# Output-projection overlap in the last block: fill work of the final scan block's score stage, and the load order of the output weights

A Trainium2 kernel in Tile, reviewed for correctness before it was run.

## The reference

~~~python
import jax, jax.numpy as jnp
from jax import lax
import numpy as np
D_MODEL = 1024
BATCH = 1
SEQ = 4096
DEPTH = 1
CHUNK = 64
D_MIX = D_MODEL
D_POOL = D_MIX // 2
D_RWKV = D_MIX - D_POOL
POOL_WINDOWS = (2, 4, 8, 16)
N_POOL_GROUPS = len(POOL_WINDOWS)
POOL_GROUP = D_POOL // N_POOL_GROUPS
HEAD_SIZE = 64
N_RWKV_HEADS = D_RWKV // HEAD_SIZE
DECAY_LORA = 64
ICLR_LORA = 64
RWKV_SPLITS = (D_RWKV, DECAY_LORA, D_RWKV, D_RWKV, ICLR_LORA, D_RWKV)
D_RWKV_SEG = sum(RWKV_SPLITS)
N_IN = 2 * D_POOL + D_RWKV_SEG
NORM_EPS = 1e-6
GN_EPS = 64e-5
L2_EPS = 1e-12
kernel_name = "hybrid_pool_rwkv7_adaln_block"
def _rmsnorm(x, g):
    xf = x.astype(jnp.float32)
    y = xf * lax.rsqrt(jnp.mean(xf * xf, axis=-1, keepdims=True) + NORM_EPS)
    return (y * g.astype(jnp.float32)).astype(x.dtype)
def _multiscale_pool_diff(u):
    T = u.shape[1]
    cs = jnp.cumsum(u, axis=1)
    pos = jnp.arange(1, T + 1)
    outs = []
    for g, win in enumerate(POOL_WINDOWS):
        sl = slice(g * POOL_GROUP, (g + 1) * POOL_GROUP)
        csg = cs[..., sl]
        lagged = jnp.pad(csg, ((0, 0), (win, 0), (0, 0)))[:, :T]
        count = jnp.minimum(pos, win).astype(u.dtype)
        mean = (csg - lagged) / count[None, :, None]
        outs.append(mean - u[..., sl])
    return jnp.stack(outs, axis=2)
def _rwkv7_scan(r, decay, k, v, kk, a):
    B, T, H, N = r.shape
    xs = tuple(jnp.moveaxis(t, 1, 0) for t in (r, decay, k, v, -kk, kk * a))
    def step(S, inp):
        r_t, w_t, k_t, v_t, am_t, b_t = inp
        sa = jnp.einsum('bhij,bhj->bhi', S, am_t)
        S = (S * w_t[:, :, None, :]
             + sa[..., None] * b_t[:, :, None, :]
             + v_t[..., None] * k_t[:, :, None, :])
        y = jnp.einsum('bhij,bhj->bhi', S, r_t)
        return S, y
    S0 = jnp.zeros((B, H, N, N), jnp.float32)
    _, ys = lax.scan(step, S0, xs)
    return jnp.moveaxis(ys, 0, 1)
def setup_inputs(seed: int = 0) -> dict:
    key = jax.random.key(seed)
    ks = jax.random.split(key, 24)
    f32 = jnp.float32
    L = DEPTH
    nrm = lambda k, s: jax.random.normal(k, s, f32)
    return {
        "x": nrm(ks[0], (BATCH, SEQ, D_MODEL)),
        "c": nrm(ks[1], (BATCH, D_MODEL)),
        "w_ada": nrm(ks[2], (L, D_MODEL, 3 * D_MODEL)) * (0.5 * D_MODEL ** -0.5),
        "b_ada": nrm(ks[3], (L, 3 * D_MODEL)) * 0.01,
        "norm_g": 1.0 + 0.01 * nrm(ks[4], (L, D_MODEL)),
        "w_in": nrm(ks[5], (L, D_MODEL, N_IN)) * D_MODEL ** -0.5,
        "pool_w": nrm(ks[6], (L, N_POOL_GROUPS, POOL_GROUP, POOL_GROUP)) * POOL_GROUP ** -0.5,
        "pool_scale": 1.0 + 0.02 * nrm(ks[7], (L, D_POOL)),
        "mu_shift": jax.random.uniform(ks[8], (L, D_RWKV_SEG), f32),
        "w0": jax.random.uniform(ks[9], (L, D_RWKV), f32, minval=-6.0, maxval=0.0),
        "w_up": nrm(ks[10], (L, DECAY_LORA, D_RWKV)) * 0.1,
        "a0": nrm(ks[11], (L, D_RWKV)) * 0.1,
        "a_up": nrm(ks[12], (L, ICLR_LORA, D_RWKV)) * (0.5 * ICLR_LORA ** -0.5),
        "k_k": 0.85 + 0.02 * nrm(ks[13], (L, D_RWKV)),
        "k_a": 1.0 + 0.02 * nrm(ks[14], (L, D_RWKV)),
        "r_k": nrm(ks[15], (L, D_RWKV)) * 0.1,
        "ln_w": 1.0 + 0.02 * nrm(ks[16], (L, D_RWKV)),
        "ln_b": nrm(ks[17], (L, D_RWKV)) * 0.01,
        "w_out": nrm(ks[18], (L, D_MIX, D_MODEL)) * D_MIX ** -0.5,
        "final_g": 1.0 + 0.01 * nrm(ks[19], (D_MODEL,)),
    }
def reference(x, c, w_ada, b_ada, norm_g, w_in, pool_w, pool_scale, mu_shift, w0,
              w_up, a0, a_up, k_k, k_a, r_k, ln_w, ln_b, w_out, final_g):
    B, T, _ = x.shape
    H, N = N_RWKV_HEADS, HEAD_SIZE
    f32 = jnp.float32
    split_idx = list(np.cumsum(RWKV_SPLITS)[:-1])
    for l in range(DEPTH):
        mod = c @ w_ada[l] + b_ada[l]
        shift, scale, gate = jnp.split(mod, 3, axis=-1)
        h = _rmsnorm(x, norm_g[l]) * (1.0 + scale[:, None, :]) + shift[:, None, :]
        p = h @ w_in[l]
        pool_u = p[..., :D_POOL]
        pool_z = p[..., D_POOL:2 * D_POOL]
        seg = p[..., 2 * D_POOL:]
        diff = _multiscale_pool_diff(pool_u.astype(f32))
        y_pool = jnp.einsum('btgc,gcd->btgd', diff, pool_w[l].astype(f32))
        y_pool = y_pool.reshape(B, T, D_POOL) * pool_scale[l].astype(f32)
        y_pool = y_pool * jax.nn.silu(pool_z.astype(f32))
        seg = seg.astype(f32)
        prev = jnp.pad(seg, ((0, 0), (1, 0), (0, 0)))[:, :T]
        seg = seg + (prev - seg) * mu_shift[l].astype(f32)
        r, w_lo, k, v, a_lo, z = jnp.split(seg, split_idx, axis=-1)
        w_raw = w0[l] + jnp.tanh(w_lo) @ w_up[l].astype(f32)
        w_raw = -jax.nn.softplus(-w_raw) - 0.5
        decay = jnp.exp(-jnp.exp(w_raw))
        a = jax.nn.sigmoid(a0[l] + a_lo @ a_up[l].astype(f32))
        kk = (k * k_k[l]).reshape(B, T, H, N)
        kk = kk / jnp.maximum(jnp.linalg.norm(kk, axis=-1, keepdims=True), L2_EPS)
        k = k * (1.0 + (a - 1.0) * k_a[l])
        rh, kh, vh = (t.reshape(B, T, H, N) for t in (r, k, v))
        yh = _rwkv7_scan(rh, decay.reshape(B, T, H, N), kh, vh, kk,
                         a.reshape(B, T, H, N))
        mu = jnp.mean(yh, axis=-1, keepdims=True)
        var = jnp.mean(jnp.square(yh - mu), axis=-1, keepdims=True)
        yh = (yh - mu) * lax.rsqrt(var + GN_EPS)
        yh = yh * ln_w[l].reshape(H, N) + ln_b[l].reshape(H, N)
        bonus = jnp.sum(rh * kh * r_k[l].reshape(H, N), axis=-1, keepdims=True) * vh
        y_rwkv = (yh + bonus).reshape(B, T, D_RWKV) * jax.nn.silu(z)
        mix = jnp.concatenate([y_pool, y_rwkv], axis=-1).astype(x.dtype)
        out = mix @ w_out[l]
        x = x + gate[:, None, :] * out
    return _rmsnorm(x, final_g)
_first_inputs = setup_inputs
def setup_inputs(seed=0):
    import zlib
    import numpy as np
    out = dict(_first_inputs(seed))
    spreads = {}
    factors = {'b_ada': 5.366,
     'norm_g': 8.0,
     'pool_scale': 8.0,
     'a0': 5.537,
     'k_k': 3.919,
     'k_a': 4.291,
     'ln_w': 8.0,
     'ln_b': 8.0,
     'final_g': 5.699}
    for name, (base, spread) in spreads.items():
        noise = np.random.default_rng([zlib.crc32(name.encode()), seed]).standard_normal(out[name].shape)
        drawn = base * np.exp(spread * noise) if base else spread * noise
        out[name] = __import__('jax').numpy.asarray(drawn.astype(out[name].dtype))
    for name, factor in factors.items():
        out[name] = (out[name] * factor).astype(out[name].dtype)
    return out
_narrow_inputs = setup_inputs
def setup_inputs(seed=0):
    out = dict(_narrow_inputs(seed))
    wider = {'pool_scale': 12.0,
     'w0': 7.72,
     'w_up': 12.0,
     'k_k': 12.0,
     'ln_w': 12.0,
     'ln_b': 12.0,
     'final_g': 6.53}
    for name, times in wider.items():
        mean = out[name].mean()
        out[name] = (mean + times * (out[name] - mean)).astype(out[name].dtype)
    return out
_drawn_inputs = setup_inputs
def setup_inputs(seed=0):
    import zlib
    import numpy as np
    out = dict(_drawn_inputs(seed))
    spreads = {}
    factors = {'w0': 5.291, 'w_up': 8.0, 'k_k': 27.657, 'ln_w': 8.0, 'ln_b': 35.775}
    for name, (base, spread) in spreads.items():
        noise = np.random.default_rng([zlib.crc32(name.encode()), seed]).standard_normal(out[name].shape)
        drawn = base * np.exp(spread * noise) if base else spread * noise
        out[name] = __import__('jax').numpy.asarray(drawn.astype(out[name].dtype))
    for name, factor in factors.items():
        out[name] = (out[name] * factor).astype(out[name].dtype)
    return out
~~~

## The kernel before

This version passed the check below.

Parts that the change does not touch are left out, as marked.

~~~python
import itertools
import math
from contextlib import ExitStack
import concourse.bass as bass
import concourse.tile as tile
from concourse import mybir
from concourse.masks import make_identity
from concourse._compat import with_exitstack
F32 = mybir.dt.float32
F32R = mybir.dt.float32r
F16 = mybir.dt.float16
I32 = mybir.dt.int32
AF = mybir.ActivationFunctionType
ALU = mybir.AluOpType
AX = mybir.AxisListType
PSUM = bass.MemoryType.PSUM
DRAM = bass.MemoryType.DRAM
P = 128
D = 1024
KT = D // P
NPAIR = 4
NH = 8
HS = 64
C = 64
NM_POOL = 8
NM_RWKV = 17
HALO = 32
NORM_EPS = 1e-6
GN_EPS = 64e-5
L2_EPS = 1e-12
EXP_HALF = math.exp(-0.5)
WINDOWS = (2, 4, 8, 16)
V_BADA = 0
V_NG = 24
V_PS = 32
V_MU = 36
V_W0 = 53
V_A0 = 57
V_KK = 61
V_KA = 65
V_RK = 69
V_LNW = 73
V_LNB = 77
NV = 81
# ... lines 45 to 60 left out
):
    nc = tc.nc
    T = x.shape[0]
# ... lines 64 to 67 left out
    NCH = TB2 // C
    NI = NCH * NH
    FS, FE, FT, FQ, FA, FB, FY = 2, 2, 12, 4, 3, 2, 2
    FI = [4] * 16
    PF = 0.6
    PRI = 400
    V, A, G, PE, SP = nc.vector, nc.scalar, nc.gpsimd, nc.tensor, nc.sync
    cpool = ctx.enter_context(tc.tile_pool(name="cpool", bufs=1))
    dram = ctx.enter_context(tc.tile_pool(name="dram", bufs=1, space=DRAM))
    hT_hi = dram.tile([KT, P, HALO + T], F16, tag="hhi", name="hT_hi")
    hT_lo = dram.tile([KT, P, HALO + T], F16, tag="hlo", name="hT_lo")
    wo_d = [dram.tile([KT, P, D], F32, tag=f"wo{i}", name=f"wo_d{i}") for i in range(2)]
    mixp_d = [dram.tile([P, NPAIR, TB1], F32, tag=f"mp{i}", name=f"mixp{i}") for i in range(NB1)]
    mixr_d = [dram.tile([P, NPAIR, TB1], F32, tag=f"mr{i}", name=f"mixr{i}") for i in range(NB1)]
    ident = cpool.tile([P, P], F32, name="ident")
    make_identity(nc, ident)
    nhalf = cpool.tile([P, 16], F32, name="nhalf")
    G.memset(nhalf, -0.5)
    vec = cpool.tile([P, NV], F32, name="vec")
    SP.dma_start(vec, vecs)
    up = cpool.tile([P, 512], F32, name="up")
    SP.dma_start(up, lora_up)
    def pow2_scale(pool, psp, am, n, name):
        mx = pool.tile([P, 8], F32, tag="p2_mx", name=f"{name}_mx")
        for j0 in range(0, n, 4):
            m = min(4, n - j0)
            pt = psp.tile([P, 512], F32, tag="misc", name=f"{name}_t{j0}")
# ... lines 95 to 98 left out
        eb = pool.tile([P, 8], I32, tag="p2_eb", name=f"{name}_eb")
        V.tensor_scalar(eb[:, :n], mx[:, :n].bitcast(I32), 0x7F800000, None, op0=ALU.bitwise_and)
        si = cpool.tile([P, 2 * n], I32, tag=f"{name}_si", name=f"{name}_si")
# ... lines 102 to 108 left out
    w2pool = w2stack.enter_context(tc.tile_pool(name="w2pool", bufs=1))
    w2_hi, w2_lo = {}, {}
    x0 = [w2pool.tile([P, TB1], F32, tag=f"w2{'hl'[k % 2]}{13 + k // 2}", name=f"x0_{k}") for k in range(KT)]
    c1 = cpool.tile([P, NM_RWKV], F32, name="c1")
    c2 = cpool.tile([P, NM_RWKV], F32, name="c2")
    with ExitStack() as ph:
        st = ph.enter_context(tc.tile_pool(name="st", bufs=8))
        w1pool = ph.enter_context(tc.tile_pool(name="w1pool", bufs=1))
        sm = ph.enter_context(tc.tile_pool(name="sm1", bufs=2))
        wk = ph.enter_context(tc.tile_pool(name="wk1", bufs=2))
        psm = ph.enter_context(tc.tile_pool(name="psm1", bufs=2, space=PSUM))
        psp = ph.enter_context(tc.tile_pool(name="psp1", bufs=5, space=PSUM))
        ones = w1pool.tile([P, P], F32, name="ones")
        G.memset(ones, 1.0)
        cb = w1pool.tile([P, D], F32, name="cb")
        crow = w1pool.tile([P, D], F32, tag="junk", name="crow")
        SP.dma_start(crow[0:1], c)
        for j in range(2):
            pt = psm.tile([P, 512], F32, tag="misc", name=f"cb{j}")
            PE.matmul(pt, ones[0:1, :], crow[0:1, j * 512 : j * 512 + 512], start=True, stop=True)
            A.copy(cb[:, j * 512 : j * 512 + 512], pt)
        mod = w1pool.tile([P, 24], F32, name="mod")
        order = list(range(8, 16)) + list(range(0, 8)) + list(range(16, 24))
        junk = w1pool.tile([P, D], F32, tag="junk", name="junk")
        def ada(j):
            wt = st.tile([P, D], F32, tag="st", name=f"wada{j}")
# ... lines 135 to 139 left out
        w1_hi = [w1pool.tile([P, KT, P], F16, tag=f"w1h{m}", name=f"w1h{m}") for m in range(NM_POOL)]
        w1_lo = [w1pool.tile([P, KT, P], F16, tag=f"w1l{m}", name=f"w1l{m}") for m in range(NM_POOL)]
        ez = w1pool.tile([P, 4], F32, name="ez")
        eu = w1pool.tile([P, 4], F32, name="eu")
        def prep_group(raws, his, los, name):
            n = len(raws)
            am = sm.tile([P, 8], F32, tag="am", name=f"{name}_am")
# ... lines 147 to 152 left out
        def load_x(b, j):
            xt = st.tile([P, D], F32, tag="st", name=f"xt{b}_{j}")
            SP.dma_start(xt, x[b * TB1 + j * P : b * TB1 + (j + 1) * P, :])
            return xt
        def row_scale(b, ss):
            V.tensor_scalar(ss, ss, 1.0 / D, NORM_EPS, op0=ALU.mult, op1=ALU.add)
            rs = sm.tile([P, 4], F32, tag="rs", name=f"rs{b}")
            G.tensor_tensor(rs, ss, nhalf[:, :4], op=ALU.pow)
            pr = psm.tile([P, 512], F32, tag="misc", name=f"pr{b}")
            for j in range(4):
                PE.transpose(pr[:, j * P : (j + 1) * P], rs[:, j : j + 1].to_broadcast([P, P]), ident)
            rb = wk.tile([P, 512], F32, tag="rb", name=f"rb{b}")
            A.copy(rb, pr)
            return rb
        def rms(b, xs):
            ss = sm.tile([P, 4], F32, tag="ss", name=f"ss{b}")
# ... lines 169 to 172 left out
        def hidden(b, rb, k):
            t0 = b * TB1
            hi = wk.tile([P, 512], F16, tag="hi", name=f"hi{b}_{k}", bufs=11)
            lo = wk.tile([P, 512], F16, tag="lo", name=f"lo{b}_{k}", bufs=11)
# ... lines 177 to 182 left out
            else:
                xk = wk.tile([P, 512], F32, tag="xk", name=f"xk{b}_{k}", bufs=5)
# ... lines 185 to 192 left out
        def load_z(q):
            zr[q] = []
            for g in (2 * q, 2 * q + 1):
                raw = st.tile([P, KT, P], F32, tag="st", name=f"wz{g}")
# ... lines 197 to 204 left out
        def load_u(q):
            ur[q] = []
            for g in (2 * q, 2 * q + 1):
                wu = st.tile([P, D], F32, tag="st", name=f"wuT{g}")
                SP.dma_start(wu, w_uT[g])
                ur[q].append(wu)
        def prep_u(q):
            raws = []
            for g in (2 * q, 2 * q + 1):
                wu = ur[q][g - 2 * q]
                raw = st.tile([P, KT, P], F32, tag="st", name=f"wu{g}")
                for k2 in range(2):
                    pt = psm.tile([P, 512], F32, tag="misc", name=f"wup{g}_{k2}")
# ... lines 218 to 229 left out
        def load_x0(k):
            SP.dma_start(x0[k], xT[k * P : (k + 1) * P, 0:TB1])
            sq = wk.tile([P, TB1], F32, tag="tz", name=f"sq{k}", bufs=4)
            A.activation(sq, x0[k], AF.Square)
            if k == 0:
                pm.append(psm.tile([P, TB1], F32, tag="misc", name="pm"))
            PE.matmul(pm[0], ones, sq, start=(k == 0), stop=(k == KT - 1))
        def rms0():
            sb = wk.tile([P, TB1], F32, tag="tz", name="sb", bufs=4)
            A.copy(sb, pm[0])
            pt = psm.tile([P, 512], F32, tag="misc", name="sbt")
            for j in range(4):
                PE.transpose(pt[:, j * P : (j + 1) * P], sb[:, j * P : (j + 1) * P], ident)
            ss = sm.tile([P, 4], F32, tag="ss", name="ss0")
# ... lines 244 to 246 left out
        pw = w1pool.tile([P, 4, P], F32, name="pw")
        def load_pw():
            SP.dma_start(pw, pool_w)
        shift_s = w1pool.tile([P, KT], F32, name="shift_s")
        gs_s = w1pool.tile([P, KT], F32, name="gs_s")
        hb = w1pool.tile([P, 2], F32, name="hb")
# ... lines 253 to 292 left out
        def prep_w2(g):
            ms = [0, 1, 2, 3, 4] if g == 0 else list(range(4 * g + 1, 4 * g + 5))
            rs = []
            for m in ms:
                raw = st.tile([P, KT, P], F32, tag="st", name=f"w2raw{m}")
                SP.dma_start(raw, w_in[NM_POOL + m])
                rs.append(raw)
                w2_hi[m] = w2pool.tile([P, KT, P], F16, tag=f"w2h{m}", name=f"w2h{m}")
                w2_lo[m] = w2pool.tile([P, KT, P], F16, tag=f"w2l{m}", name=f"w2l{m}")
# ... lines 302 to 304 left out
            iw = sm.tile([P, 5], F32, tag="iw", name=f"iw{g}")
# ... lines 306 to 309 left out
        def prep_gate():
# ... lines 311 to 313 left out
            grow = gate["row"] = w1pool.tile([P, D], F32, tag="junk", name="grow")
            for k2 in range(2):
                pt = psm.tile([P, 512], F32, tag="misc", name=f"gr{k2}")
# ... lines 317 to 320 left out
        def prep_wo(k):
            wt = st.tile([P, D], F32, tag="st", name=f"wo{k}")
            SP.dma_start(wt, w_out[k])
            V.tensor_mul(wt, wt, gate["row"])
            hi = st.tile([P, D], F32R, tag="st", name=f"woh{k}")
            A.copy(hi, wt)
            SP.dma_start(wo_d[0][k], hi.bitcast(F32))
            lo = st.tile([P, D], F32R, tag="st", name=f"wol{k}")
            V.tensor_sub(lo, wt, hi.bitcast(F32))
            SP.dma_start(wo_d[1][k], lo.bitcast(F32))
        zh = w1pool.tile([P, KT, HALO], F16, name="zh")
# ... lines 332 to 334 left out
        rc = w1pool.tile([P, 16], F32, name="rc")
        for t in range(16):
            G.memset(rc[:, t : t + 1], 1.0 / (t + 1))
        rcg = w1pool.tile([P, 4, 16], F32, name="rcg")
        for g, win in enumerate(WINDOWS):
            V.tensor_scalar_max(rcg[:, g, :], rc, 1.0 / win)
        halo = w1pool.tile([P, 4, 16], F32, name="halo")
        G.memset(halo, 0.0)
        def proj(b, hs, ms):
            pps = [psp.tile([P, 512], F32, tag="pp", name=f"pp{b}_{m}") for m in ms]
            for k, (hi, lo) in enumerate(hs):
                for m, pp in zip(ms, pps):
                    PE.matmul(pp, w1_hi[m][:, k, :], hi, start=(k == 0), stop=False)
                    PE.matmul(pp, w1_hi[m][:, k, :], lo, start=False, stop=False)
                    PE.matmul(pp, w1_lo[m][:, k, :], hi, start=False, stop=(k == KT - 1))
            return pps
        def gated(b, g, pz):
            tz = wk.tile([P, 512], F32, tag="tz", name=f"tz{b}_{g}", bufs=4)
# ... lines 353 to 355 left out
        def pooled(b, g, pu, tz):
            win = WINDOWS[g]
            up = wk.tile([P, 528], F32, tag="up", name=f"up{b}_{g}")
# ... lines 359 to 362 left out
            while sh < win:
                nlo = 16 - (win - 2 * sh) if 2 * sh < win else 16
                nx = wk.tile([P, 528], F32, tag=f"sum{sh % 3}", name=f"sum{b}_{g}_{sh}", bufs=1)
                V.tensor_add(nx[:, nlo:528], cur[:, nlo:528], cur[:, nlo - sh : 528 - sh])
                cur, sh = nx, 2 * sh
            df = wk.tile([P, 512], F32, tag="df", name=f"df{b}_{g}")
# ... lines 369 to 379 left out
        NA = 3
        for b in range(NB1):
# ... lines 382 to 404 left out
            if b + 1 < NB1:
                hs = nh + [hidden(b + 1, rb, k) for k in range(NA, KT)]
    with ExitStack() as ph:
        k2c = ph.enter_context(tc.tile_pool(name="k2c", bufs=1))
        hp = ph.enter_context(tc.tile_pool(name="hp", bufs=3))
        wk = ph.enter_context(tc.tile_pool(name="wk2", bufs=1))
        sm = ph.enter_context(tc.tile_pool(name="sm2", bufs=2))
        blk = ph.enter_context(tc.tile_pool(name="blk", bufs=1))
        ps_pj = ph.enter_context(tc.tile_pool(name="ps_pj", bufs=3, space=PSUM))
        ps_sc = ph.enter_context(tc.tile_pool(name="ps_sc", bufs=2, space=PSUM))
        ps_x = ph.enter_context(tc.tile_pool(name="ps_x", bufs=2, space=PSUM))
        ps_s = ph.enter_context(tc.tile_pool(name="ps_s", bufs=1, space=PSUM))
        bones = k2c.tile([P, P], F32, name="bones")
        cmat = k2c.tile([P, P], F32, name="cmat")
# ... lines 419 to 422 left out
        hsel = k2c.tile([P, 32], F32, name="hsel")
# ... lines 424 to 426 left out
        ssb = k2c.tile([P, TB2], F32, name="ssb")
        mask = k2c.tile([P, P], F32, name="mask")
        G.memset(mask, 1.0)
        for pb in range(2):
            for fb in range(2):
                mv = mask[64 * pb : 64 * pb + 64, 64 * fb : 64 * fb + 64]
                G.affine_select(
                    out=mv, in_=mv, pattern=[[1, 64]],
                    compare_op=ALU.is_gt if fb == 0 else ALU.is_ge,
                    fill=0.0, base=0, channel_multiplier=-1,
                )
        rst = k2c.tile([P, TB2], F32, name="rst")
# ... lines 439 to 441 left out
        pv = k2c.tile([P, 9, 4], F32, name="pv")
# ... lines 443 to 449 left out
        NPT = 2
        Ppad = [k2c.tile([P, NCH, C + 1], F32, name=f"Ppad{j}") for j in range(NPT)]
        for t_ in Ppad:
            G.memset(t_[:, :, 0:1], 1.0)
        one = k2c.tile([P, 1], F32, name="one")
        G.memset(one, 1.0)
        S = k2c.tile([P, NPAIR, HS], F32, name="S")
        G.memset(S, 0.0)
        cexp = -EXP_HALF * 0.5
        def front(b, f):
# ... lines 460 to 462 left out
            for q in range(2):
                for hx, tag, src in ((hh, "hh", hT_hi), (hl, "hl", hT_lo)):
                    ht = hp.tile([P, 4, TB2 + 1], F16, tag=tag, name=f"{tag}{b}_{q}")
                    SP.dma_start(ht, src[4 * q : 4 * q + 4, :, a0_:a1_].rearrange("k p t -> p k t"))
                    hx += [ht[:, k, :] for k in range(4)]
            def seg(m, name, bufs=2):
                pp = ps_pj.tile([P, TB2 + 1], F32, tag="pj", name=f"pj{b}_{m}")
                for k in range(KT):
                    if k:
                        yield
                    unpin(PE.matmul(pp, w2_hi[m][:, k, :], hh[k], start=(k == 0), stop=False))
                    PE.matmul(pp, w2_hi[m][:, k, :], hl[k], start=False, stop=False)
                    PE.matmul(pp, w2_lo[m][:, k, :], hh[k], start=False, stop=(k == KT - 1))
                sg = wk.tile([P, TB2], F32, tag=name, name=f"{name}{b}_{m}", bufs=bufs)
                A.activation(sg, pp[:, 1:], AF.Identity, bias=0.0, scale=c1[:, m : m + 1])
                V.scalar_tensor_tensor(sg, pp[:, :TB2], c2[:, m : m + 1], sg, op0=ALU.mult, op1=ALU.add)
                return sg
            AR = blk.tile([P, NPAIR, NCH, 2, C], F32, tag="AR", name=f"AR{b}", bufs=2)
            bon = blk.tile([P, NPAIR, TB2], F32, tag="bon", name=f"bon{b}", bufs=2)
            szt = blk.tile([P, NPAIR, TB2], F32, tag="szt", name=f"szt{b}", bufs=2)
            pc = blk.tile([P, NPAIR, NCH], F32, tag="pc", name=f"pc{b}", bufs=2)
            UV = blk.tile([P, NCH, 512], F32, tag="UV", name=f"UV{b}", bufs=2)
# ... lines 485 to 491 left out
            for p in range(NPAIR):
                kS = yield from seg(1 + 4 * p, "kS")
                sq = wk.tile([P, TB2], F32, tag=f"sq{p}", name=f"sq{b}_{p}")
# ... lines 495 to 499 left out
                pl, pa = (ps_pj.tile([P, TB2], F32, tag="pj", name=f"{n}{b}_{p}") for n in ("pl", "pa"))
                PE.matmul(pl, up[0:64, ps_], lo[0:64], start=True, stop=True)
                PE.matmul(pa, up[64:128, ps_], lo[64:128], start=True, stop=True)
                tw = wk.tile([P, TB2], F32, tag="tw", name=f"tw{b}_{p}")
                A.activation(tw, pl, AF.Tanh, bias=pv[:, HW0, p : p + 1], scale=0.5)
                ta = wk.tile([P, TB2], F32, tag="ta", name=f"ta{b}_{p}")
                A.activation(ta, pa, AF.Tanh, bias=pv[:, HA0, p : p + 1], scale=0.5)
                A.activation(tw, tw, AF.Identity, bias=one, scale=1.0)
                L = wk.tile([P, TB2], F32, tag="L", name=f"L{b}_{p}")
# ... lines 509 to 511 left out
                Pi = wk.tile([P, TB2], F32, tag="Pi", name=f"Pi{b}_{p}")
# ... lines 513 to 517 left out
                if p == 0:
                    BK = f["BK"] = blk.tile([P, NPAIR, NCH, 2, C], F32, tag="BK", name=f"BK{b}")
                tb = wk.tile([P, TB2], F32, tag="L", name=f"tb{b}_{p}")
# ... lines 521 to 530 left out
                rk = wk.tile([P, TB2], F32, tag="rk", name=f"rk{b}_{p}")
# ... lines 532 to 534 left out
                tz = wk.tile([P, TB2], F32, tag="L", name=f"tz{b}_{p}")
                A.activation(tz, zS, AF.Tanh, bias=0.0, scale=0.5)
                V.scalar_tensor_tensor(szt[:, p, :], tz, 1.0, zS, op0=ALU.add, op1=ALU.mult)
                def cent(p=p, vS=vS):
                    vps = ps_pj.tile([P, 4, P], F32, tag="pj", name=f"vps{b}_{p}")
# ... lines 540 to 550 left out
                def late(p=p, rk=rk, vS=vS):
                    pb = ps_pj.tile([P, TB2], F32, tag="pj", name=f"pb{b}_{p}")
# ... lines 553 to 559 left out
        def scores(b, f, fill):
            AR, BK = f["AR"], f["BK"]
            d2 = sm.tile([64, NI], F32, tag="d2", name=f"d2_{b}")
            d2T = sm.tile([P, 32], F32, tag="d2T", name=f"d2T{b}")
            sc = blk.tile([P, NI, P], F32, tag="sc", name=f"sc{b}")
            BT = blk.tile([P, NCH, 512], F32, tag="BT", name=f"BT{b}")
            for ch in range(NCH):
                pts = [pool.tile([P, 512], F32, tag=tg, name=f"scp{b}_{ch}_{tg}") for pool, tg in ((ps_sc, "sc"), (ps_x, "px"))]
# ... lines 568 to 576 left out
                for hq in range(2):
# ... lines 578 to 581 left out
                    )
                fill(FS + 1)
                if ch == 2:
                    pt = ps_sc.tile([P, 512], F32, tag="sc", name=f"d2p{b}")
# ... lines 586 to 594 left out
                if ch in (0, 3):
                    f["todo"].pop(0)()
                fill(FS)
                if ch % 2 == 0:
                    run(gns[0], 1)
            f["sc"], f["BT"], f["d2T"] = sc, BT, d2T
        def inverse(b, f, fill):
            fi = iter(FI)
            sc, d2T = f["sc"], f["d2T"]
            MT = f["UV"][0:64].rearrange("q c (h t) -> q (c h) t", h=NH)
            Ab = blk.tile([P, 32, 32], F32, tag="Ab", name=f"Ab{b}")
            W = blk.tile([P, 16, 32], F32, tag="W", name=f"W{b}")
            with tc.high_priority(offset=PRI):
                for kb in range(2):
                    o = 32 * kb
                    V.transpose(Ab[o : o + 32], sc[o : o + 32, :, o : o + 32].rearrange("s i t -> s t i"))
                V.tensor_mul(Ab[0:64], Ab[0:64], d2T[0:64].unsqueeze(2).to_broadcast([64, 32, 32]))
                A.copy(Ab[64:128], Ab[0:64])
                for g in range(2):
                    V.tensor_copy(W[64 * g : 64 * g + 64], Ab[0:64].rearrange("q (t g) s -> q t g s", g=2)[:, :, g, :])
            fill(next(fi))
            BK, BT = f["BK"], f["BT"]
            for ch in range(NCH):
                pt = ps_sc.tile([P, 512], F32, tag="sc", name=f"btp{b}_{ch}")
                for p in range(NPAIR):
                    PE.transpose(pt[:, p * P : (p + 1) * P], BK[:, p, ch].rearrange("q a t -> q (a t)"), ident)
                A.copy(BT[:, ch, :], pt)
                fill(FE)
            for k in range(30, 0, -1):
                r0 = (k + 1) // 2
                n = 16 - r0
                tmp = blk.tile([P, 16, 32], F32, tag="Wt", name=f"Wt{b}_{k}")
                with tc.high_priority(offset=PRI):
                    V.tensor_mul(
                        tmp[:, :n, :k],
                        W[:, r0:, k : k + 1].to_broadcast([P, n, k]),
                        Ab[:, k : k + 1, :k].to_broadcast([P, n, k]),
                    )
                    V.tensor_add(W[:, r0:, :k], W[:, r0:, :k], tmp[:, :n, :k])
                if k % 2 == 0:
                    fill(next(fi))
            Wf = W.rearrange("q t c -> q (t c)")
            MQ = blk.tile([P, NI, 32], F32, tag="Ab", name=f"MQ{b}")
            with tc.high_priority(offset=PRI):
                for kb in range(2):
                    for g in range(2):
                        q0 = 64 * g + 32 * kb
                        o = Wf[q0 : q0 + 32, g : g + 1]
                        G.memset(bass.AP(tensor=o.tensor, offset=o.offset, ap=[list(o.ap)[0], [34, 16]]), 1.0)
                V.tensor_mul(W, W, d2T.unsqueeze(1).to_broadcast([P, 16, 32]))
                for g in range(2):
                    V.transpose(MT[:, :, 0:32].rearrange("c i (t g) -> c g t i", g=2)[:, g], W[64 * g : 64 * g + 64])
                V.transpose(MQ[0:32], MT[0:32, :, 0:32])
                A.copy(MT[32:64, :, 32:64], MT[32:64, :, 0:32])
                G.memset(MT[32:64, :, 0:32], 0.0)
            fill(FT)
            f["px"] = [ps_x.tile([P, 512], F32, tag="px", name=f"px{b}_{hf}") for hf in range(2)]
            run(lead(b, f, 0))
            pt = ps_sc.tile([P, 512], F32, tag="sc", name=f"qp{b}")
            for j in range(8):
                for q in range(4):
                    i = 8 * q + j
                    PE.matmul(pt[32 * q : 32 * q + 32, j * 32 : (j + 1) * 32], sc[0:32, i, 32:64], MQ[0:32, i, :], start=True, stop=True)
            for q in range(4):
                A.copy(MQ[32:64, 8 * q : 8 * q + 8, :], pt[32 * q : 32 * q + 32, 0:256].rearrange("t (i c) -> t i c", c=32))
            fill(FQ)
            pt = ps_sc.tile([P, 512], F32, tag="sc", name=f"m21p{b}")
            for j in range(8):
                for q in range(4):
                    i = 8 * q + j
                    PE.matmul(pt[32 * q : 32 * q + 32, j * 32 : (j + 1) * 32], MQ[32:64, i, :], MT[32:64, i, 32:64], start=True, stop=True)
            for q in range(4):
                A.copy(MT[0:32, 8 * q : 8 * q + 8, 32:64], pt[32 * q : 32 * q + 32, 0:256].rearrange("c (i t) -> c i t", t=32))
        pin = [False]
        def ordered(mm):
            pin[0] = True
            return tc.keep_in_program_order(mm)
        def unpin(mm):
            if pin[0]:
                tc.keep_in_program_order(mm)
                pin[0] = False
        def lead(b, f, ch):
            UV, sc, (pe, po) = f["UV"], f["sc"], f["px"]
            par = 256 * (ch % 2)
            for p in range(NPAIR):
                for hf, px in ((0, pe), (1, po)):
                    h, o = 2 * p + hf, 64 * hf
                    ordered(PE.matmul(
                        px[o : o + 64, par + p * HS : par + (p + 1) * HS], sc[64:128, ch * NH + h, 0:64],
                        UV[64:128, ch, h * HS : (h + 1) * HS], start=(p == 0), stop=False, skip_group_check=True,
                    ))
                yield
        def chain(b, f, fill):
            AR, UV, sc, BT, pc = f["AR"], f["UV"], f["sc"], f["BT"], f["pc"]
            MT = UV[0:64].rearrange("q c (h t) -> q (c h) t", h=NH)
            pe, po = f["px"]
            uo = 4 * HS
            for ch in range(NCH):
                par = 256 * (ch % 2)
                psn = ps_s.tile([P, 512], F32, tag="psn", name=f"psn{b}_{ch}")
                if ch % 2 == 0:
                    y = blk.tile([P, 512], F32, tag="y", name=f"y{b}_{ch}", bufs=3)
                yv = y[64 * (ch % 2) : 64 * (ch % 2) + 64].rearrange("q (j f e) -> q j f e", f=2, e=HS)
                uv = UV[0:64, ch, :].rearrange("q (j f e) -> q j f e", f=2, e=HS)
                for p in range(NPAIR):
                    cs = slice(par + p * HS, par + (p + 1) * HS)
                    for ar in range(2):
                        for hf, px in ((0, pe), (1, po)):
                            o, ro = 64 * hf, 64 * (hf ^ ar)
                            ordered(PE.matmul(
                                px[ro : ro + 64, cs], AR[o : o + 64, p, ch, ar, :], S[o : o + 64, p, :],
                                start=(p == 0 and ar == 1), stop=(ar == 0), skip_group_check=True,
                            ))
                xa = blk.tile([64, 2, 256], F32, tag="W", name=f"xa{b}_{ch}")
                for hf, px in ((0, pe), (1, po)):
                    with tc.high_priority(offset=PRI):
                        A.copy(xa[:, hf, :], px[64 * hf : 64 * hf + 64, par : par + 256])
                fill(FA)
                nl = lead(b, f, ch + 1) if ch + 1 < NCH else iter(())
                for p in range(NPAIR):
                    for hf in range(2):
                        ordered(PE.matmul(
                            psn[64 * hf : 64 * hf + 64, uo + p * HS : uo + (p + 1) * HS],
                            MT[:, ch * NH + 2 * p + hf, :], xa[:, hf, p * HS : (p + 1) * HS],
                            start=True, stop=True, skip_group_check=True,
                        ))
                    run(nl, 1)
                for hf in range(2):
                    with tc.high_priority(offset=PRI):
                        A.copy(uv[:, :, hf], psn[64 * hf : 64 * hf + 64, uo:].rearrange("q (j e) -> q j e", e=HS))
                run(gns[0], 1)
                Sd = blk.tile([P, NPAIR, HS], F32, tag="Wt", name=f"Sd{b}_{ch}")
                V.tensor_mul(Sd, S, pc[:, :, ch : ch + 1].to_broadcast([P, NPAIR, HS]))
                fill(FB)
                for h in range(NH):
                    o, e = 64 * (h % 2), slice(h * HS, (h + 1) * HS)
                    ordered(PE.matmul(
                        psn[o : o + 64, (h // 2) * HS : (h // 2 + 1) * HS], BT[:, ch, e], UV[:, ch, e],
                        start=True, stop=True, skip_group_check=True,
                    ))
                with tc.high_priority(offset=PRI):
                    for p in range(NPAIR):
                        V.scalar_tensor_tensor(
                            S[:, p, :], psn[:, p * HS : (p + 1) * HS], pc[:, p, ch : ch + 1], Sd[:, p, :], op0=ALU.mult, op1=ALU.add,
                        )
                for h in range(NH):
                    hf, o = h % 2, 64 * (1 - h % 2)
                    ordered(PE.matmul(
                        (pe, po)[hf][o : o + 64, par + (h // 2) * HS : par + (h // 2 + 1) * HS],
                        sc[:, ch * NH + h, 64:128], UV[:, ch, h * HS : (h + 1) * HS],
                        start=False, stop=True, skip_group_check=True,
                    ))
                for hf, px in ((0, pe), (1, po)):
                    o = 64 * (1 - hf)
                    A.copy(yv[:, :, hf], px[o : o + 64, par : par + 256].rearrange("q (j e) -> q j e", e=HS))
                run(gns[0])
                if ch % 2 == 1:
                    gns[0] = gn(b, f, ch // 2, y)
                    run(gns[0], 1)
                fill(FY)
        def gn(b, f, j, y):
            bon, szt = f["bon"], f["szt"]
            ysq = blk.tile([P, 512], F32, tag="y", name=f"ysq{b}_{j}", bufs=3)
            A.activation(ysq, y, AF.Square)
            var = sm.tile([P, NH], F32, tag="var", name=f"var{b}_{j}")
            V.tensor_reduce(var, ysq.rearrange("q (h j) -> q h j", h=NH), axis=AX.X, op=ALU.add)
            V.tensor_scalar(var, var, 1.0 / HS, GN_EPS, op0=ALU.mult, op1=ALU.add)
            rstd = sm.tile([P, NH], F32, tag="rstd", name=f"rstd{b}_{j}")
            G.tensor_tensor(rstd, var, nhalf[:, :NH], op=ALU.pow)
            yield
            V.tensor_mul(
                y.rearrange("q (h j) -> q h j", h=NH), y.rearrange("q (h j) -> q h j", h=NH),
                rstd.unsqueeze(2).to_broadcast([P, NH, HS]),
            )
            yield
            gn_out(b, f, j, y)
        def gn_out(b, f, j, y):
            bon, szt = f["bon"], f["szt"]
            pt = ps_sc.tile([P, 512], F32, tag="sc", name=f"ytp{b}_{j}")
            mx = blk.tile([P, NPAIR, P], F32, tag="y", name=f"mx{b}_{j}", bufs=3)
            for p in range(NPAIR):
                PE.transpose(pt[:, p * P : (p + 1) * P], y[:, p * P : (p + 1) * P], ident)
            for p in range(NPAIR):
                A.activation(mx[:, p, :], pt[:, p * P : (p + 1) * P], AF.Identity, bias=pv[:, HLB, p : p + 1], scale=pv[:, HLW, p : p + 1])
            V.tensor_add(mx, mx, bon[:, :, j * P : (j + 1) * P])
            V.tensor_mul(mx, mx, szt[:, :, j * P : (j + 1) * P])
            t0 = b * TB2 + j * P
            SP.dma_start(mixr_d[t0 // TB1][:, :, t0 % TB1 : t0 % TB1 + P], mx)
        wo = [[[None, None] for _ in range(KT)] for _ in range(2)] + [[]]
        def load_wo():
            i = 0
            for k in range(KT):
                for part in range(2):
                    for n in range(2):
                        tg = f"w2{'hl'[i % 2]}{i // 2}"
                        wt = w2pool.tile([P, 512], F32R, tag=tg, name=f"wo{part}_{k}_{n}")
                        SP.dma_start(wt.bitcast(F32), wo_d[part][k, :, 512 * n : 512 * n + 512])
                        wo[part][k][n] = wt
                        i += 1
            for n in range(2):
                fg = w2pool.tile([P, 512], F32, tag=f"w2{'hl'[n]}{NM_RWKV - 1}", name=f"fg{n}")
                SP.dma_start(fg, final_g[:, 512 * n : 512 * n + 512].to_broadcast([P, 512]))
                wo[2].append(fg)
        def run(g, n=100000):
            for _ in range(n):
                if next(g, run) is run:
                    return
        def project(b):
            bd, o = b * TB2 // TB1, b * TB2 % TB1
            if b % 2 == 0:
                mh = blk.tile([P, KT, TB2], F32R, tag="AR", name=f"mh{b}", bufs=2)
                ml = blk.tile([P, KT, TB2], F32R, tag="UV", name=f"ml{b}", bufs=2)
            else:
                mh = blk.tile([P, KT, TB2], F32R, tag="BK", name=f"mh{b}")
                ml = [wk.tile([P, TB2], F32R, tag=n, name=f"ml{b}_{n}{i}", bufs=2) for i in range(2) for n in ("kS", "rS", "vS", "zS")]
            for q, src in enumerate((mixp_d, mixr_d)):
                ks = slice(4 * q, 4 * q + 4)
                mk = blk.tile([P, 4, TB2], F32, tag=("bon", "szt")[q], name=f"mk{b}_{q}", bufs=2)
                SP.dma_start(mk, src[bd][:, :, o : o + TB2])
                A.copy(mh[:, ks, :], mk)
                if b % 2 == 0:
                    V.tensor_sub(ml[:, ks, :], mk, mh[:, ks, :].bitcast(F32))
                else:
                    for k in range(4 * q, 4 * q + 4):
                        V.tensor_sub(ml[k], mk[:, k - 4 * q], mh[:, k, :].bitcast(F32))
            for j in range(TB2 // P):
                t0 = b * TB2 + j * P
                xt = [hp.tile([P, 512], F32, tag=("hh", "hl")[n], name=f"x3_{b}_{j}_{n}") for n in range(2)]
                ss = sm.tile([P, 2], F32, tag="ss3", name=f"ss3_{b}_{j}")
                ts_ = slice(j * P, (j + 1) * P)
                for n in range(2):
                    ns = slice(512 * n, 512 * n + 512)
                    SP.dma_start(xt[n], x[t0 : t0 + P, ns])
                    po = ps_pj.tile([P, 512], F32, tag="pj", name=f"po{b}_{j}_{n}")
                    for k in range(KT):
                        unpin(PE.matmul(po, mh[:, k, ts_], wo[0][k][n], start=(k == 0), stop=False))
                        PE.matmul(po, mh[:, k, ts_], wo[1][k][n], start=False, stop=False)
                        PE.matmul(po, (ml[:, k] if b % 2 == 0 else ml[k])[:, ts_], wo[0][k][n], start=False, stop=(k == KT - 1))
                        yield
                    V.tensor_add(xt[n], po, xt[n])
                    sq = blk.tile([P, 512], F32, tag="Ab", name=f"sq3_{b}_{j}_{n}")
                    A.activation(sq, xt[n], AF.Square, accum_out=ss[:, n : n + 1])
                rs = sm.tile([P, 1], F32, tag="rs3", name=f"rs3_{b}_{j}")
                V.tensor_add(rs, ss[:, 0:1], ss[:, 1:2])
                V.tensor_scalar(rs, rs, 1.0 / D, NORM_EPS, op0=ALU.mult, op1=ALU.add)
                G.tensor_tensor(rs, rs, nhalf[:, :1], op=ALU.pow)
                for n in range(2):
                    V.scalar_tensor_tensor(xt[n], xt[n], rs, wo[2][n], op0=ALU.mult, op1=ALU.mult)
                    SP.dma_start(out[t0 : t0 + P, 512 * n : 512 * n + 512], xt[n])
        gns = [iter(())]
        fs = {0: {}}
        run(front(0, fs[0]))
        for b in range(NB2):
            f = fs[b]
            nf = fs[b + 1] = {}
            gf = front(b + 1, nf) if b + 1 < NB2 else iter(())
            fill = lambda n, gf=gf: run(gf, n)
            scores(b, f, fill)
            if b == NB2 - 1:
                gp = itertools.chain(*(project(q) for q in range(NB2)))
                fill = lambda n: run(gp, math.ceil(n * PF))
            inverse(b, f, fill)
            chain(b, f, fill)
            run(gf)
            if b + 2 == NB2 or NB2 == 1:
                load_wo()
        run(gns[0])
        run(gp)
    w2stack.close()
_INS = ["x", "xT", "c", "w_ada", "vecs", "w_in", "w_uT", "pool_w", "lora_up", "w_out", "final_g"]
def _layout(inputs):
    import numpy as np
    g = {k: np.asarray(v) for k, v in inputs.items()}
    x = np.ascontiguousarray(g["x"][0])
    cols = lambda a: np.reshape(a, (-1, P)).T
    w = g["w_in"][0]
    mu = g["mu_shift"][0]
    dp = 512
    base = 2 * dp
    r0, wl0, k0, v0, al0, z0 = 0, 512, 576, 1088, 1600, 1664
    lora_cols = np.concatenate([np.arange(wl0, wl0 + 64), np.arange(al0, al0 + 64)])
    order = [lora_cols]
    for p in range(NPAIR):
        for o in (k0, r0, v0, z0):
            order.append(np.arange(o + p * P, o + (p + 1) * P))
    tiles = [np.arange(m * P, (m + 1) * P) for m in range(NM_POOL)] + [base + o for o in order]
    w_t = np.stack([w[:, t].reshape(KT, P, P).transpose(1, 0, 2) for t in tiles])
    vecs = np.concatenate(
        [cols(g["b_ada"][0]), cols(g["norm_g"][0]), cols(g["pool_scale"][0])]
        + [mu[o][:, None] for o in order]
        + [cols(g[n][0]) for n in ("w0", "a0", "k_k", "k_a", "r_k", "ln_w", "ln_b")],
        axis=1,
    )
    return {
        "x": x,
        "xT": x.T,
        "c": g["c"],
        "w_ada": g["w_ada"][0].T,
        "vecs": vecs,
        "w_in": w_t,
        "w_uT": w[:, :dp].T.reshape(4, P, D),
        "pool_w": g["pool_w"][0].transpose(1, 0, 2),
        "lora_up": np.concatenate([g["w_up"][0], g["a_up"][0]], axis=0),
        "w_out": g["w_out"][0].reshape(KT, P, D),
        "final_g": g["final_g"].reshape(1, D),
    }
def kernel(**inputs):
    import numpy as _np
    import concourse.bacc as _bacc
    import concourse.tile as _tile
    from concourse import mybir as _mybir
    from concourse.bass_utils import run_bass_kernel_spmd as _run
    laid = _layout(inputs)
    T = laid["x"].shape[0]
    nc = _bacc.Bacc("TRN2", target_bir_lowering=False, num_devices=1)
    arrays, args = {}, []
    for name in _INS:
        a = _np.ascontiguousarray(laid[name])
        arrays[f"in_{name}_dram"] = a
        args.append(nc.dram_tensor(f"in_{name}_dram", a.shape, _mybir.dt.from_np(a.dtype), kind="ExternalInput").ap())
    args.append(nc.dram_tensor("out_0_dram", (T, D), F32, kind="ExternalOutput").ap())
    with _tile.TileContext(nc) as tc:
        kernel_body(tc, *args)
    r = _run(nc, [arrays], core_ids=[0])
    return r.results[0]["out_0_dram"].reshape(1, T, D)
~~~

## The change

In the last scan block there is no next front stage to interleave, so the score stage had nothing to fill its gaps. The change builds the projection generator before `scores`, so projection matmuls also run there and less work is left for the tail. `load_wo` now loads all weight pieces of output half `n=0` before those of `n=1`, because a projection tile consumes every `k` of one half first.

~~~diff
--- before.py
+++ after.py
@@ -782,11 +782,11 @@
             SP.dma_start(mixr_d[t0 // TB1][:, :, t0 % TB1 : t0 % TB1 + P], mx)
         wo = [[[None, None] for _ in range(KT)] for _ in range(2)] + [[]]
         def load_wo():
             i = 0
-            for k in range(KT):
-                for part in range(2):
-                    for n in range(2):
+            for n in range(2):
+                for k in range(KT):
+                    for part in range(2):
                         tg = f"w2{'hl'[i % 2]}{i // 2}"
                         wt = w2pool.tile([P, 512], F32R, tag=tg, name=f"wo{part}_{k}_{n}")
                         SP.dma_start(wt.bitcast(F32), wo_d[part][k, :, 512 * n : 512 * n + 512])
                         wo[part][k][n] = wt
@@ -848,12 +848,12 @@
             f = fs[b]
             nf = fs[b + 1] = {}
             gf = front(b + 1, nf) if b + 1 < NB2 else iter(())
             fill = lambda n, gf=gf: run(gf, n)
-            scores(b, f, fill)
             if b == NB2 - 1:
                 gp = itertools.chain(*(project(q) for q in range(NB2)))
                 fill = lambda n: run(gp, math.ceil(n * PF))
+            scores(b, f, fill)
             inverse(b, f, fill)
             chain(b, f, fill)
             run(gf)
             if b + 2 == NB2 or NB2 == 1:
~~~

## The check

The check is the build for the chip, then a run in the instruction-level simulator with its race detector on. The run must end, and the outputs must be finite and agree with the reference within bounds. The ways it can end:

A. it passes
B. a data race: two accesses to the same memory (SBUF, PSUM or DRAM) that nothing orders, a PSUM bank conflict among them
C. a semaphore race: a wait that different increments can meet, or an increment or clear that is not ordered with a wait and can change what the wait sees
D. deadlock or hang: instructions wait on each other for ever, whether the build finds the cycle, the simulator stops, or the run times out
E. NaN or inf turns up in an output or on the way
F. wrong values: finite, but they differ from the reference by more than the check allows
G. a read of memory that was never written or still holds another tile's data, or an access out of bounds
H. the build refuses the kernel: no space, an operand or instruction that the hardware rules do not allow, or a check of the builder such as low-precision accumulation
I. the chip stops the program with an error

## The review, before the run

Sizes: `d2T` has 32 columns, so `NI`=32, `NCH`=4 and `TB2`=256. With T=4096, `NB2`=16, and one `project` yields 2·2·8=32 times.

**Run-ahead.** With `PF`=0.6, the visible fills in `scores(15)` give 4·(2+2)=16 steps. `inverse` gives 16·3+4·2+8+3=67, and `chain` gives 4·(2+2+2)=24. The total is 107 of 512, which ends inside `project(3)`. The mix data of block 15 are read only by `project(15)`, under the final `run(gp)` and after `run(gns[0])`. No DRAM read is traced ahead of its write.

**Weights.** `load_wo` is traced at `b + 2 == NB2`, before block 15. The counter `i` still covers 0..31, so the tags are w2h0..w2l15, each once, 2048 bytes against 2048. `wo[part][k][n] = wt` is indexed by the loop names, so only the tag of each piece moves. The loads wait for the release of `front(15)`'s weights, and that front is fully traced by `run(gf)`.

**`bon` / `szt` (2 slots), the least trusted place.** `project(0)` now writes `mk` in `scores(15)` at ch=0. `gn_out(14,1)` still reads `bon14` and `szt14`, and it is traced at ch=2 by `run(gns[0], 1)`. A tile's release depends on all its accessors, so the `mk` DMA waits for `gn_out(14,1)`.
- That function needs an `sc` PSUM slot after `d2p`, a `y` slot and unpinned transposes. None of these needs the projection.
- The earlier version already had such an inversion. `sq3_0_0_0` (tag `Ab`, one slot) was traced at step 9, before the `k` loop that still reads `Ab15`.

**`pj` PSUM (3 banks).** The order becomes po000, the `todo` tile at ch=0, po001, then the `todo` tile at ch=3. po000 waits for `mk`, hence for `gn_out(14,1)`. In the printed lines nothing shows that to wait for the deferred `cent`/`late` work, which feeds `UV15` and `bon15`. Likely no cycle.

**`Ab` (1 slot).** `sq3_0_0_0` (step 9, ch=2) now precedes `Ab15`. It needs only `project(0)`'s first tile, which is independent of `inverse(15)`. Seven more squares, up to `sq3_1_1_1` at step 65, lie between `Ab15` and `MQ15`.
- They need `BK15` released by the BT transposes, and `hh`/`hl` slots released by earlier squares and stores.
- Nothing among them waits on `MQ15`. This costs time and closes no cycle.

**`AR`, `UV`, `BK`, `kS`..`zS`.**
- `mh0` and `ml0` take the slots of `AR14` and `UV14`, whose last readers are in `chain(14)`.
- `project(1)` begins at step 33. The last BK transpose is traced before step 27.
- `project(2)` reuses the slots of `mh0` and `ml0`.
- `project(3)` starts at step 97 (ch=2) and reuses `project(1)`'s buffers.

**Pinned PE order.** `unpin` places the first projection matmul after an `ordered` one into the pinned sequence. In `chain(15)` the pinned steps are 84, 86, ..., 106, and steps 98 onward now belong to `project(3)`. Their inputs are `mk3` after `mk2`, `mh3` after `mh1`, and a `pj` bank freed by `V.tensor_add(xt[n], po, xt[n])`. None waits on a later step of `chain(15)`. If the pin is still set from `chain(14)`, the first projection matmul must precede `lead(15,0)`, on which it does not depend.

**PSUM groups.** Each `po` owns a whole bank with its own start and stop, so no other group's start clears its bits. GpSimd touches only SBUF in `rs`.

**Numerics.** Each `po` sums the same terms in the same `k` order, so values should not change. No dtype, shape or access pattern changes. Races on reused slots are closed by Tile's releases.

**Left open.** The omitted lines of `scores` could hold another fill. That would move the step counts, but the dependencies above would still run one way.

Chances: A 91%, B 1%, C 1%, D 4%, E 0.5%, F 1%, G 1%, H 0.5%, I 0%.

Forecast: A

## The result

The version deadlocked.

~~~text
DeadlockException: Deadlock detected!
Tile mk0_1_22541 (needed by I-22542, InstDMACopy from kernel.py::813) is waiting for a slot of tag 'szt' of pool 'blk' (bufs=2); all of that tag's slots are held by szt14_20057, szt15_21267.
Tile mk0_0_22537 (needed by I-22538, InstDMACopy from kernel.py::813) is waiting for a slot of tag 'bon' of pool 'blk' (bufs=2); all of that tag's slots are held by bon14_20056, bon15_21266.
Tile x3_1_1_0_22924 (needed by I-22927, InstDMACopy from kernel.py::827) is waiting for a slot of tag 'hh' of pool 'hp' (bufs=3); all of that tag's slots are held by x3_0_0_0_22545, x3_0_1_0_22694, x3_1_0_0_22819.
Tile x3_1_1_1_22925 (needed by I-22968, InstDMACopy from kernel.py::827) is waiting for a slot of tag 'hl' of pool 'hp' (bufs=3); all of that tag's slots are held by x3_0_0_1_22546, x3_0_1_1_22695, x3_1_0_1_22820.
If the tiles on a line above must be live at the same time, raise bufs= for their tag or give some of them another tag.
  line 916, in kernel: with _tile.TileContext(nc) as tc:
~~~

## The repair

A later version passed the same check. Against the failing version:

~~~diff
--- before.py
+++ after.py
@@ -846,18 +846,19 @@
         run(front(0, fs[0]))
         for b in range(NB2):
             f = fs[b]
             nf = fs[b + 1] = {}
             gf = front(b + 1, nf) if b + 1 < NB2 else iter(())
             fill = lambda n, gf=gf: run(gf, n)
             if b == NB2 - 1:
                 gp = itertools.chain(*(project(q) for q in range(NB2)))
                 fill = lambda n: run(gp, math.ceil(n * PF))
+                run(gns[0])
             scores(b, f, fill)
             inverse(b, f, fill)
             chain(b, f, fill)
             run(gf)
             if b + 2 == NB2 or NB2 == 1:
                 load_wo()
         run(gns[0])
         run(gp)
     w2stack.close()
~~~

## Why

**What the tool shows.** `mk0_0` waits for a `bon` slot held by `bon14` and `bon15`. `mk0_1` waits for an `szt` slot held by `szt14` and `szt15`. Both tags have `bufs=2`.

**Code order.** The holder `bon14` is written first, for block 14. Its last reader is `gn_out(14,1)`, through `V.tensor_add(mx, mx, bon[:, :, j * P : (j + 1) * P])`. `szt14` is read just after it.

That reader is traced late. `chain(14)` at `ch=3` creates the generator and runs it to its first `yield`. In `scores(15)`, `run(gns[0], 1)` at `ch=0` takes it to the second `yield`. The one at `ch=2` finally reaches `gn_out`.

The change binds `fill` to `project` before `scores(b, f, fill)`. `fill(FS + 1)` at `ch=0` now advances `gp` by ceil(3·0.6)=2 steps, and the first step loads both `mk0` tiles. The code order becomes `bon14`, `bon15`, `mk0_0`, then the last read of `bon14`. The waiter stands before the read that must free its holder.

Before the change, `fill` in `scores(15)` ran an empty iterator. `mk0` then came in `inverse(15)`, after `gn_out(14,1)`.

**The `x3` lines are a consequence.** The `x` loads do not need `mk0`, so they ran ahead and filled the three `hh` and three `hl` slots. Their tiles are freed only after `V.tensor_add(xt[n], po, xt[n])`, whose `po` needs `mh`, and `mh` needs `mk`.

**What is not settled.** An inversion alone is not always fatal. In the version that passed, `sq3_0_0_0` (tag `Ab`, one slot) is traced at step 9, before the `k` loop that reads `Ab15`. A deadlock also needs an edge from the blocked projection back to `gn_out(14,1)`, and the message does not print it. Two candidates fit, and others are not excluded:
- The first projection matmul goes through `unpin`. If `pin[0]` is still set from `chain(14)`, it is kept in program order. If that order also binds the later transposes of `gn_out(14,1)`, the cycle closes: matmul, `mh0`, `mk0`, `bon14`, `gn_out`, transposes, matmul. Whether `pin[0]` is set depends on yields in omitted lines of `front`, and the reach of `keep_in_program_order` is not shown.
- The `todo` tile at `ch=0` takes a `pj` slot after `po0_0_0`. Omitted lines of `scores` before `ytp14_1` could depend on that work.

**The repair.** The one added line, `run(gns[0])`, stands before `scores` in the last block. It traces the rest of `gn(14,1)`, including `gn_out`, before any step of `project`. The release of `bon14` and `szt14` then rests only on code before `mk0`, and neither candidate edge then runs from the projection back to it. This is a cure, since the order changes and no check is relaxed. The later `run(gns[0], 1)` calls in `scores` find an exhausted generator and do nothing.

The message names no `wo` tile, and the repaired version keeps the new loop order in `load_wo`. It also keeps the early `fill`, so overlapping the projection with `scores(15)` passes the check once the normalisation is drained first. Giving `mk` tags of its own could be another way out; not run, and whether the space suffices is not shown.

## On a chip

No program reaches a chip, because the scheduler finds no order and the build stops. The wait was found among the scheduler's slot and order constraints, and the message does not print the full cycle. In the Trainium skill, "Debugging Trainium Hangs" lists an unsatisfiable set of dependencies or semaphore waits among the usual causes of a kernel hang. How this kernel would behave if forced onto a chip is not run.

## The review in hindsight

The review picked the right place. It called `bon` / `szt` the least trusted, counted that `mk0` comes at `ch=0` and `gn_out(14,1)` at `ch=2`, and saw that the load must wait for the later read.

It then closed the suspicion with: "That function needs an `sc` PSUM slot after `d2p`, a `y` slot and unpinned transposes. None of these needs the projection." This took for granted that the scheduler may move those transposes, and everything before them in their tags, past the blocked projection. The reach of `keep_in_program_order` was not known. The review itself wrote "If the pin is still set from `chain(14)`", but tested that pin only against `lead(15,0)` and not against the transposes of `gn_out(14,1)`, which are traced between that matmul and `lead(15,0)`.

The `Ab` precedent was used as comfort. It shows that one inversion was harmless in one place. It says nothing about this one, where the projection's first, possibly pinned, matmul sits between the waiter and the freeing read.

Before any run, the code showed a tag with two slots, both holders live, and the third tile's first write ahead of the first holder's last read. That deserved far more than 4% for D. The lines left out are no fault of the review.

## What to carry to other kernels

When work is moved earlier and its tiles share a tag with older tiles, list the holders of that tag and place each one's last read or write in code order, including those inside generators that are advanced a step at a time. A new tile that needs a holder's slot and is written before that holder's last read can get the slot only if the scheduler can carry that read, and everything it waits for, past the blocked work, so pinned instructions and shared tag order must be checked against it. Draining the pending generator before the moved work starts puts the freeing read first in code order, which passed here; the other tags that the moved work shares still have to be checked.
